# A change to a kernel

A Trainium2 kernel in raw Bass. Each change is traced through the code before it is run; then its result is given, and at the end why.

## The inputs

From the reference program:

~~~python
D_MODEL = 2048
BATCH = 1
SEQ = 256
DEPTH = 2
DEC_BATCH = 8
DEC_SEQ = 4
PAST_LEN = 2048
PAGE_SIZE = 128
N_MIXERS = 2
N_HG = (DEPTH + 1) // 2
N_GLA = DEPTH // 2
HG_KEY = 128
HG_HEADS = D_MODEL // HG_KEY
HG_VAL = D_MODEL // HG_HEADS
HG_DIM = HG_HEADS * HG_KEY
GLA_HEADS = 4
GLA_KEY_DIM = D_MODEL // 2
GLA_VAL_DIM = D_MODEL
GLA_KEY = GLA_KEY_DIM // GLA_HEADS
GLA_VAL = GLA_VAL_DIM // GLA_HEADS
GLA_RANK = 16
GLA_GATE_NORM = 16.0
GLA_IN = 2 * GLA_KEY_DIM + 2 * GLA_VAL_DIM + GLA_RANK
D_FF = 4 * D_MODEL
CHUNK = 64
ALPHA = (2.0 * DEPTH) ** 0.25
BETA = (8.0 * DEPTH) ** -0.25
EPS = 1e-5
kernel_name = "hgrn2_gla_adaln_deepnorm_step"
_drawn_inputs = setup_inputs
def setup_inputs(seed: int = 0) -> dict:
    key = jax.random.key(seed)
    ks = jax.random.split(key, 32)
    nrm = lambda k, shape, s: jax.random.normal(k, shape, jnp.float32) * s
    d_sc = D_MODEL ** -0.5
    hg_w_in = jnp.concatenate([
        nrm(ks[0], (N_HG, D_MODEL, HG_DIM), d_sc),
        nrm(ks[1], (N_HG, D_MODEL, HG_DIM), d_sc),
        nrm(ks[2], (N_HG, D_MODEL, HG_DIM), d_sc * BETA),
        nrm(ks[3], (N_HG, D_MODEL, HG_DIM), d_sc)], -1)
    gla_w_in = jnp.concatenate([
        nrm(ks[4], (N_GLA, D_MODEL, GLA_KEY_DIM), d_sc),
        nrm(ks[5], (N_GLA, D_MODEL, GLA_KEY_DIM), d_sc),
        nrm(ks[6], (N_GLA, D_MODEL, GLA_VAL_DIM), d_sc * BETA),
        nrm(ks[7], (N_GLA, D_MODEL, GLA_VAL_DIM), d_sc),
        nrm(ks[8], (N_GLA, D_MODEL, GLA_RANK), d_sc)], -1)
    return {
        "x_prompt": nrm(ks[9], (BATCH, SEQ, D_MODEL), 1.0),
        "x_sample": nrm(ks[10], (DEC_BATCH, DEC_SEQ, D_MODEL), 1.0),
        "state_hgrn": nrm(ks[11], (N_HG, DEC_BATCH, HG_HEADS, HG_KEY, HG_VAL), 0.5),
        "state_gla": nrm(ks[12], (N_GLA, DEC_BATCH, GLA_HEADS, GLA_KEY, GLA_VAL), 0.5),
        "c_prompt": nrm(ks[13], (BATCH, D_MODEL), 1.0),
        "c_sample": nrm(ks[14], (DEC_BATCH, D_MODEL), 1.0),
        "w_ada": nrm(ks[15], (DEPTH, D_MODEL, 6 * D_MODEL), d_sc * 0.5),
        "b_ada": nrm(ks[16], (DEPTH, 6 * D_MODEL), 0.02),
        "ln_w": 1.0 + nrm(ks[17], (DEPTH, 2, D_MODEL), 0.02),
        "ln_b": nrm(ks[18], (DEPTH, 2, D_MODEL), 0.02),
        "hg_w_in": hg_w_in,
        "hg_lb_raw": nrm(ks[19], (N_HG, HG_DIM), 0.5),
        "hg_norm_w": 1.0 + nrm(ks[20], (N_HG, HG_DIM), 0.02),
        "hg_w_out": nrm(ks[21], (N_HG, HG_DIM, D_MODEL), HG_DIM ** -0.5 * BETA),
        "gla_w_in": gla_w_in,
        "gla_w_gk2": nrm(ks[22], (N_GLA, GLA_RANK, GLA_KEY_DIM), GLA_RANK ** -0.5),
        "gla_b_gk": nrm(ks[23], (N_GLA, GLA_KEY_DIM), 0.1),
        "gla_norm_w": 1.0 + nrm(ks[24], (N_GLA, GLA_VAL_DIM), 0.02),
        "gla_w_out": nrm(ks[25], (N_GLA, GLA_VAL_DIM, D_MODEL), GLA_VAL_DIM ** -0.5 * BETA),
        "w_up": nrm(ks[26], (DEPTH, D_MODEL, D_FF), d_sc),
        "w_down": nrm(ks[27], (DEPTH, D_FF, D_MODEL), D_FF ** -0.5 * BETA),
    }
def setup_inputs(seed=0):
    import zlib
    import numpy as np
    out = dict(_drawn_inputs(seed))
    spreads = {}
    factors = {'hg_norm_w': 8.0, 'gla_norm_w': 8.0}
    for name, (base, spread) in spreads.items():
        noise = np.random.default_rng([zlib.crc32(name.encode()), seed]).standard_normal(out[name].shape)
        drawn = base * np.exp(spread * noise) if base else spread * noise
        out[name] = __import__('jax').numpy.asarray(drawn.astype(out[name].dtype))
    for name, factor in factors.items():
        out[name] = (out[name] * factor).astype(out[name].dtype)
    return out
~~~

## The kernel

This version passes the check below. Parts that the changes do not touch are left out, as marked.

~~~python
import numpy as np
import concourse.bass as bass
from concourse import mybir
F32 = mybir.dt.float32
F32R = mybir.dt.float32r
U8 = mybir.dt.uint8
ALU = mybir.AluOpType
ACT = mybir.ActivationFunctionType
P = 128
D = 2048
KB = D // P
TP, NB, TB = 256, 8, 4
TS = NB * TB
T = TP + TS
NSEQ = 1 + NB
DEPTH = 2
# ... lines 17 to 19 left out
GLA_HEADS, GLA_K, GLA_V, GLA_RANK = 4, 256, 512, 16
# ... lines 21 to 29 left out
    def __init__(self, before, iters, steps, ada=None, emptied_by="", lead=0, opening=None, first=0):
        self.first = first
        self.before, self.iters, self.steps, self.lead = before, iters, steps, lead
        self.emptied_by = emptied_by
        self.emptied0 = {e: before.emptied0[e] + before.iters * before.emptied_by.count(e) if before else 0 for e in "AV"}
        self.ada = ada or {}
# ... lines 36 to 49 left out
        self.a0 = before.a0 + before.lead + before.iters * before.n_ada if before else 0
# ... lines 51 to 53 left out
        self.opening = opening or order[:AHEAD] + [("lead", i) for i in range(lead)] + order[AHEAD:]
        self.opening_place = {item: pos for pos, item in enumerate(self.opening)}
        assert len(self.opening) == lead + self.per
    def items(self, n):
        return self.opening if isinstance(n, int) and n == self.first else self.order
# ... lines 59 to 63 left out
        return sum(count for t, count in self.ada.items() if t < s)
# ... lines 65 to 94 left out
        st, at = self, at - RING
# ... lines 96 to 107 left out
        return kind, st.a0 + i if kind == "lead" else st.ada_tile(n, i)
HG_FIRST = [(p, t) for t in range(4) for p in range(3)] + [(3, t) for t in range(4)]
def lead_tiles(chunk, first=0, last=KB):
    return [("lead", KB * chunk + i) for i in range(first, last)]
def first_weights(first, last):
    return [("w", g) for g in range(first, last)]
# ... lines 114 to 118 left out
PAIRED = [(0, 0), (1, 0), (0, 1), (1, 1), (0, 2), (1, 2), (0, 3), (1, 3)]
# ... lines 120 to 133 stand in the diff
ADA_HG, ADA_HGO, ADA_HGO2, ADA_LN0, ADA_MLP0, ADA_LOW = 5, 13, 14, 15, 16, 20
# ... lines 135 to 143 left out
class Memory:
    def __init__(self, nc):
# ... lines 146 to 156 stand in the diff
        return t
# ... lines 158 to 167 left out
def build_program(nc, A):
    mem = Memory(nc)
# ... lines 170 to 177 left out
    ident = mem.put("ident", [P, P])
    ones = mem.put("ones", [P, P])
# ... lines 180 to 183 left out
    lnv = mem.put("lnv", [P, 2, DEPTH, 2, KB])
    vec = mem.put("vec", [P, 56])
# ... lines 186 to 196 left out
    rstd = mem.put("rstd", [P, T])
# ... lines 198 to 201 left out
    o_buf = mem.put("o_buf", [P, KB, T], at=act0)
# ... lines 203 to 207 left out
    ln = mem.scratch([(act0, half)], [("ln.h", [P, 2, 4, T]), ("ln.ada", [P, 256])])
    mlp_b = mem.scratch([(act1, end)], [("mlp.r", [P, 2, 2, T]), ("mlp.ada", [P, 512]), ("mlp.sq", [P, KB, T]), ("mlp.ds", [P, T])])
    common = lambda m: [(f"{m}.x", [P, 2, 2, T]), (f"{m}.q", [P, 2, T]), (f"{m}.k", [P, 2, T]),
# ... lines 211 to 229 stand in the diff
    sems = {}
    def S(name):
        if name not in sems:
            sems[name] = nc.alloc_semaphore(name)
        return sems[name]
# ... lines 235 to 256 left out
    ln_sum, ln_mean, ln_centered = S("ln_sum"), S("ln_mean"), S("ln_centered")
# ... lines 258 to 264 stand in the diff
    act_base = {2: 0, 5: 8 * MLP0.iters}
    def mixer(m, loads, stores, own):
        names = ("gate_log gates_ready silu_soft silu_lin silu_exp exp_ready sums_ready "
                 "level_ready level_done level_read kd_exp kd_ready turned turned_read s_turned "
                 "s_turned_read s_split s_masked o_done o_read summed rstd_ready o_ready "
                 "att_set att_spread ps_done ps_read ps_stored ss_done ss_read or_done or_read qz_set sel_set").split() + own.split()
        return {name: S(f"{m}_{name}") for name in names} | {
# ... lines 272 to 278 stand in the diff
        return slice(start, start + size) if isinstance(start, int) else bass.ds(start, size)
    def weights(w, row, col):
        return w[cols(row, 512), :].rearrange("(k p) n -> p k n", p=P)[:, :, cols(col)]
    def halves(t, L, second):
        m = 1 << (L - 1)
        if L <= 2:
            v = t.rearrange("p h t -> p (h t)").rearrange("p (b c) -> p b c", c=2 * m)
# ... lines 286 to 291 stand in the diff
        return v.to_broadcast([*v.shape[:-1], m])
# ... lines 293 to 302 left out
    def panel(st, p, n=2):
        return main[:, st.bank(p):st.bank(p) + n, 0:T]
# ... lines 305 to 310 left out
    def in_register(engine, *values):
# ... lines 312 to 317 stand in the diff
        engine.wait_ge(M["ps_stored"], 16 * prompt)
# ... lines 319 to 326 left out
    def _(sp):
        for dst, src in ((ident[:, :], A["const_ident"]), (boot["c"][0:1, :], A["c_prompt"]),
                         (boot["c"][1:NSEQ, :], A["c_sample"])):
            sp.dma_start(dst, src).then_inc(c_loaded, 16)
        for dst, src in ((boot["x"][:, 0, :], A["x_prompt"][0, 0:P, :]), (boot["x"][:, 1, :], A["x_prompt"][0, P:TP, :]),
                         (boot["x"][0:TS, 2, :], A["x_sample"].rearrange("b t d -> (b t) d"))):
# ... lines 333 to 391 left out
        run(HG, hg_tile, written_out=2)
# ... lines 393 to 396 left out
        run(GLO, out_tile(gla_out, GLO_ORDER))
# ... lines 398 to 403 stand in the diff
        mm, turn = nc.tensor.matmul, nc.tensor.transpose
# ... lines 405 to 423 left out
        def ada(st, n, i, kb, bank, col, first, kind="a"):
            slot, count = st.ring(n, kind, i)
# ... lines 426 to 430 left out
        def ada_turn(count, places, src):
            pe.wait_ge(ada_copied, count)
            for i, place in enumerate(places):
                last = turn(place, src[:, i * P:(i + 1) * P], ident[:, :])
# ... lines 435 to 445 stand in the diff
                   tile_position=(0, 32 * j))
# ... lines 447 to 530 left out
        def near_scores(bank, at, lhs, rhs, c, L, start=True, stop=True):
            step = 1 if L <= 5 else 2
            for j in range(0, 4, step):
                k = c + 32 * j
                last = mm(bank[32 * j:32 * j + 32, at:at + 32], lhs[:, k:k + 32],
                          rhs[:, k:k + 32] if L <= 5 else rhs[:, k + 32:k + 64], start=start, stop=stop,
                          skip_group_check=True, tile_position=(0, 32 * j))
# ... lines 538 to 572 left out
        def hg_turn(pn, h):
# ... lines 574 to 579 left out
            for j, (src, t) in enumerate([("v", 0), ("v", 1), ("k", 0), ("k", 1)]):
                src = hg["v"] if src == "v" else hg["x"][:, 1]
                last = turn(b6[:, j * P:(j + 1) * P], src[:, h, t * P:(t + 1) * P], ident[:, :])
# ... lines 583 to 591 stand in the diff
            pe.wait_ge(H["qz_set"], 1)
# ... lines 593 to 602 left out
        def hg_out_head(pn, h):
# ... lines 604 to 610 left out
            else:
                pe.wait_ge(H["o_read"], 2 * pn + 1)
            tm, att = hg["tm"], hg["att"]
# ... lines 614 to 620 stand in the diff
        def hg_sum(pn, h):
            pe.wait_ge(H["o_read"], 2 * pn + h + 1)
            if h == 0:
# ... lines 624 to 630 stand in the diff
# ... lines 631 to 793 left out
        def mlp(st, event, with_ada):
            for n in range(st.iters):
                for s in range(64):
# ... lines 797 to 812 left out
# ... lines 813 to 819 stand in the diff
                        first = st.first_ada(batch)
# ... lines 821 to 832 left out
        def gl_level(n, L, prev):
# ... lines 834 to 836 left out
            if L == 0:
                pe.wait_ge(panel_read["A"], GLA.emptied(n, 1)[1])
                if prev:
                    pe.wait_ge(G["ss_read"], 8 * n)
                    pe.wait_ge(G["o_read"], 4 * n)
            else:
                pe.wait_ge(G["level_ready"], 8 * n + L)
            if L == 1 and prev:
                pe.wait_ge(G["rstd_ready"], n)
# ... lines 846 to 863 left out
        def gl_gate(n, j, prev):
            if j == 0:
                if prev:
                    pe.wait_ge(G["ps_read"], 2 * n)
                else:
                    pe.wait_ge(G["low_read"], 1)
                pe.wait_ge(G["gk2_loaded"], 16 * (n + 1))
            else:
                pe.wait_ge(G["gk_read"], 2 * n + 1)
            mm(b6[:, 0:T], gl["gk2"][:, j, :], gl["low"][:, :],
               start=True, stop=True).then_inc(G["gk_done"], 1)
        def gl_turn_v(n, t):
            if t == 0:
                pe.wait_ge(panel_read["A"], GLA.emptied(n, 3)[1])
                pe.wait_ge(G["level_read"], 9 * n + 3)
                pe.wait_ge(mod_ready, ADA_LOW)
# ... lines 880 to 882 left out
            last.then_inc(G["turned"], 1)
# ... lines 884 to 890 stand in the diff
            pe.wait_ge(G["level_read"], 9 * n + 8)
            for t in range(2):
                for j in range(2):
                    last = turn(b5[:, (2 * t + j) * P:(2 * t + j + 1) * P], gl["x"][:, 1, j, t * P:(t + 1) * P],
                                ident[:, :])
# ... lines 896 to 902 stand in the diff
# ... lines 903 to 909 left out
        def gl_read_out(n, q):
# ... lines 911 to 915 left out
            for b in range(2):
                for j in range(2):
                    g = 32 * (2 * b + j)
                    last = mm(b7[g:g + 32, :], gl_qw[:, j, b, 32 * q:32 * q + 32],
                              gl["s0"][:, (2 * q + b) % 4, j, :], start=q == 0, stop=q == 3, skip_group_check=True,
                              tile_position=(0, g))
# ... lines 922 to 933 left out
        def gl_sample_out(n):
# ... lines 935 to 941 stand in the diff
            for v in range(4):
                last = mm(b6[:, 32 * v:32 * v + 32], gl_os[:, v * P:(v + 1) * P],
                          gl["sel"][:, :, :, :].rearrange("p q b t -> p (q b t)"), start=False, stop=v == 3,
                          skip_group_check=True)
            last.then_inc(G["oi_done"], 1)
        def gl_out_block(n, v):
# ... lines 948 to 950 left out
            if v == 1:
                pe.wait_ge(G["oi_read"], n + 1)
            if v >= 2:
                pe.wait_ge(G["o_read"], 4 * n + v - 1)
            mm(bank[:, 0:TP], gl["vt"][:, 0, v * P:(v + 1) * P], gl["att"][:, 0:2, :].rearrange("p a t -> p (a t)"),
               start=True, stop=False, skip_group_check=True)
# ... lines 957 to 967 stand in the diff
# ... lines 968 to 973 left out
                if s == 6:
                    pe.wait_ge(*((G["gk_read"], 2 * n + 2) if own else (G["ps_read"], 2 * pn + 2)))
# ... lines 976 to 982 stand in the diff
                    gl_gate(n, 0, prev)
# ... lines 984 to 1002 left out
# ... lines 1003 to 1017 stand in the diff
                gemm(GL0, 0, g, p, t, a_hi, a_lo, blocks=(1,), between=between, banks=(b5, b5))
# ... lines 1019 to 1026 left out
        layer_norm(2)
# ... lines 1028 to 1041 stand in the diff
        tally = Tally(act, act_step)
        step = tally.step
        F = nc.scalar.activation
        def cast(st, n, g):
            slot, count = st.ring(n, "w", g)
            act.wait_ge(raw_loaded[slot], 16 * count)
# ... lines 1048 to 1089 left out
        for dst, src in boots:
# ... lines 1091 to 1117 left out
        for dst, src in [(boot["masks"][32 * j:32 * j + 32], A["const_masks"][0:32, 0:6, 0:32]) for j in range(4)] + [
                (bmask[:, :], A["const_bmask"])]:
# ... lines 1120 to 1167 left out
        def hg_ada_copy(used, count, bank=b5):
# ... lines 1169 to 1178 left out
        def hg_read_out(pn):
            act.wait_ge(H["or_done"], pn + 1)
            F(hg["os"][:, :], b4[:, 0:P], ACT.Copy).then_inc(H["or_read"], 1)
        def hg_out(pn, h):
            act.wait_ge(H["o_done"], 2 * pn + h + 1)
# ... lines 1184 to 1190 stand in the diff
            head_rstd(H, 2 * pn + h + 1, b6, P)
        def hg_prompt_state(pn):
            act.wait_ge(H["ps_done"], pn + 1)
            F(hg["sp"].rearrange("p h v -> p (h v)"), b4[:, 0:256], ACT.Copy).then_inc(H["ps_read"], 1)
# ... lines 1195 to 1215 left out
        def hg_step(n, s, own, prev):
# ... lines 1217 to 1243 left out
            if own:
# ... lines 1245 to 1255 left out
                elif s == 9:
# ... lines 1257 to 1262 stand in the diff
        def hg_iteration(n, last_n=False):
# ... lines 1264 to 1273 left out
        def hg_opening():
# ... lines 1275 to 1280 left out
            hg_bounded_gate(0)
# ... lines 1282 to 1287 stand in the diff
            for L in range(1, 7):
# ... lines 1289 to 1305 left out
        def out_projection(st, tail):
            for s in range(32):
                cast(st, 0, s + AHEAD)
# ... lines 1309 to 1315 stand in the diff
            act.wait_ge(ada_used, HGO.ada_tile(0, used))
            act.wait_ge(ada_turned, count - 1)
            F(hg["ada"][:, 0:256], bank[:, 0:256], ACT.Copy).then_inc(ada_copied, 1)
# ... lines 1319 to 1365 left out
        def filler_copy(used, count, to):
            act.wait_ge(ada_used, used)
            act.wait_ge(ada_turned, count - 1)
            F(to, b6[:, 0:256], ACT.Copy).then_inc(ada_copied, 1)
# ... lines 1370 to 1441 left out
        def gl_step(n, s, own, prev):
            pn = n - 1
            if prev:
# ... lines 1445 to 1462 left out
                for v, at in enumerate((6, 7, 8, 9)):
                    if s == at:
                        act.wait_ge(G["o_done"], 4 * pn + v + 1)
                        F(o_buf[:, cols(4 * pn + v, 1), 0:TP].rearrange("p a t -> p (a t)"), (b7, b6)[v % 2][:, 0:TP],
                          ACT.Copy).then_inc(G["o_read"], 1)
                if s == 9:
# ... lines 1469 to 1475 stand in the diff
                    if prev:
                        act.wait_ge(G["gk_done"], 2 * n)
                    act.dma_start(gl["gk2"][P - GLA_RANK:P], A["gla_w_gk2"][0].rearrange("r (a c) -> r a c", c=P)
                                  [:, cols(2 * n, 2), :]).then_inc(G["gk2_loaded"], 16)
# ... lines 1480 to 1484 left out
                if s == 5:
# ... lines 1486 to 1488 left out
                    F(gl["q"][:, :, :], panel(GLA, 0), ACT.Copy, scale=GLA_K ** -0.5).then_inc(panel_read["A"], 1)
                elif s == 8:
                    panel_done(GLA, n, 7)
                    F(gl["k"][:, :, :], panel(GLA, 1), ACT.Copy).then_inc(panel_read["A"], 1)
# ... lines 1493 to 1498 stand in the diff
                    silu_soft(G, gl["g"][:, 0:2, :], panel(GLA, 4))
# ... lines 1500 to 1505 left out
                if s == 18:
                    for t in range(2):
                        act.wait_ge(G["turned"], 3 * n + t + 1)
                        F(gl["vt"][:, t, :], (b6, b7)[t][:, :], ACT.Copy).then_inc(G["turned_read"], 1)
                elif s == 19:
                    key_exp(G, gl, n)
                elif s == 20:
# ... lines 1513 to 1521 stand in the diff
                        act.wait_ge(G["ps_stored"], 32 * n)
                    gl_state_copy(n, 0)
        def gl_iteration(n, prev, last_n=False):
            for s in range(24):
# ... lines 1526 to 1532 stand in the diff
            silu_soft(G, gl["g"][:, 2:4, :], panel(GLA, 5))
        def gk_copy(n, j):
            act.wait_ge(G["gk_done"], 2 * n + j + 1)
            F(gl["x"][:, 0, j], b6[:, 0:T], ACT.Identity, bias=vec[:, cols(48 + 2 * n + j, 1)]
              ).then_inc(G["gk_read"], 1)
        def gl_opening():
# ... lines 1539 to 1556 stand in the diff
                if g >= 12:
# ... lines 1558 to 1567 left out
        out_projection(GLO, lambda s: gl_step(GLA_HEADS, s, False, True))
# ... lines 1569 to 1586 stand in the diff
        step = tally.step
        V = nc.vector
# ... lines 1589 to 1708 left out
            V.tensor_tensor(x, x, src, ALU.mult).then_inc(panel_read["V"], 1)
# ... lines 1710 to 1732 left out
                last = V.tensor_copy(hg["att"][:, :, 1, :], bank[:, 0:256].rearrange("p (h t) -> p h t", h=2))
            elif L == 7:
                last = V.tensor_copy(hg["att"][0:64, :, 0:3:2, 64:P],
                                     bank[0:64, 0:256].rearrange("p (h a t) -> p h a t", h=2, a=2))
# ... lines 1737 to 1739 left out
                    last = V.tensor_copy(hg["att"][g:g + 32, :, 0:3:2, g + 32:g + 64],
                                         bank[g:g + 32, 0:P].rearrange("p (h a t) -> p h a t", h=2, a=2))
# ... lines 1742 to 1749 left out
                last = V.tensor_copy(hg["att"][g, :, 0:3:2, g], hg["near"][g])
            last.then_inc(H["att_spread"], 1)
        def sample_split(M, count, parts):
            dve.wait_ge(M["s_turned_read"], count)
            for part, src in parts:
                last = V.tensor_tensor(part, src, part.bitcast(F32), ALU.subtract)
# ... lines 1756 to 1761 stand in the diff
# ... lines 1762 to 1765 left out
# ... lines 1766 to 1771 stand in the diff
# ... lines 1772 to 1802 left out
                V.tensor_tensor(hg["vsm"][:, h],
                                hg["ts"][:, h, :].bitcast(F32).unsqueeze(1).to_broadcast([96, NB, P]),
                                bmask[0:96, :].unsqueeze(2).to_broadcast([96, NB, P]), ALU.mult
                                ).then_inc(H["s_masked"], 1)
# ... lines 1807 to 1980 left out
        def out_projection(st, tail, e, layer):
            for s in range(32):
# ... lines 1983 to 1989 stand in the diff
# ... lines 1990 to 2153 left out
                last = V.tensor_copy(gl["att"][:, 1, :], bank[:, 0:P])
            elif L == 7:
                last = V.tensor_copy(gl["att"][0:64, 0:3:2, 64:P], bank[0:64, 0:P].rearrange("p (a t) -> p a t", a=2))
# ... lines 2157 to 2159 left out
                    last = V.tensor_copy(gl["att"][g:g + 32, 0:3:2, g + 32:g + 64],
                                         bank[g:g + 32, 0:64].rearrange("p (a t) -> p a t", a=2))
# ... lines 2162 to 2169 left out
                last = V.tensor_copy(gl["att"][g, 0:3:2, g], gl["near"][g])
# ... lines 2171 to 2185 left out
        def gl_gates(n, prev):
# ... lines 2187 to 2189 left out
            step(V.tensor_scalar(pre, pre, 1.0 / GATE_NORM, None, ALU.mult))
# ... lines 2191 to 2196 stand in the diff
                if s == 0:
                    silu_mul(G, 2 * pn + 2, gl["g"][:, 2:4, :], panel(GLA, 5), GLA, pn, 5)
                if s <= 6:
                    gl_state(pn, s + 1)
# ... lines 2201 to 2214 stand in the diff
                if s in (13, 15):
# ... lines 2216 to 2240 left out
                elif s == 23:
                    if prev:
# ... lines 2243 to 2248 stand in the diff
                    gl_step(n, s, True, prev)
# ... lines 2250 to 2266 left out
        def gl_opening():
            for g in range(6, len(GL_FIRST)):
# ... lines 2269 to 2271 left out
                    continue
# ... lines 2273 to 2281 stand in the diff
            silu_lin(G, 2, gl["g"][:, 2:4, :], panel(GLA, 5))
# ... lines 2283 to 2289 left out
        out_projection(GLO, lambda s: gl_step(GLA_HEADS, s, False, True), 4, 1)
# ... lines 2291 to 2301 stand in the diff
        nc.gpsimd.memset(eps[:, :], EPS).then_inc(boot_set, 1)
# ... lines 2303 to 2311 left out
        def step(instruction):
            nonlocal pool_steps
            pool_steps += 1
            instruction.then_inc(pool_step, 1)
            pool.wait_ge(pool_step, pool_steps)
        def feature_sum(i, before):
            for j in range(EARLY // 2):
                pool.wait_ge(z_done, before + j + 1)
                for kb in (2 * j, 2 * j + 1):
# ... lines 2321 to 2323 left out
                    add = nc.gpsimd.tensor_tensor(mu[:, :], first, z[:, kb, :], ALU.add)
# ... lines 2325 to 2346 left out
        feature_sum(2, z_before[GLO])
# ... lines 2348 to 2355 stand in the diff
    def step(self, instruction):
        self.count += 1
        instruction.then_inc(self.sem, 1)
        self.engine.wait_ge(self.sem, self.count + self.turn)
    def start(self, name):
        self.name, self.before = name, self.count
    def at(self, n, first):
        self.turn = n * STEPS[self.name] - first * STEPS[self.name]
    def end(self, iterations):
        assert self.count - self.before == STEPS[self.name], (self.name, self.count - self.before)
        self.count, self.turn = self.before + iterations * STEPS[self.name], 0
# ... lines 2367 to 2390 left out
    for name, shape in OUTPUTS:
# ... lines 2392 to 2395 left out
~~~

## The check

Each version is built for the chip and then run in the instruction-level simulator with its race detector on. The run must end, and the outputs must be finite and agree with the reference within bounds. A version can fail by a data race, a semaphore race, a deadlock, NaN or inf, wrong values, a read of memory that it has not written, or a refusal by the build. The simulator fills memory that was never written with NaN and refuses most reads of bytes that still belong to an earlier tile.

## Change 1, to the kernel above

~~~diff
--- before.py
+++ after.py
@@ -120,14 +120,14 @@
 MLP_OPENING = (first_weights(0, 3) + lead_tiles(0, 0, 8) + first_weights(3, 4) + lead_tiles(0, 8, 12) + first_weights(4, 5) +
                lead_tiles(0, 12) + first_weights(5, 6))
 for step in range(3, 64):
-    MLP_OPENING += [("a", i) for i in range(32) if step == max(6 * (i // 4), 3)] + first_weights(step + 3, min(step + 4, 64))
+    MLP_OPENING += [("a", i) for i in range(32) if step == max(12 * (i // 8), 8)] + first_weights(step + 3, min(step + 4, 64))
 HG = Stage(None, HG_PAIRS, 16, {3: 3, 4: 3, 5: 3, 6: 3, 7: 4}, "AVAV", lead=4 * KB, opening=HG_OPENING)
 HGO = Stage(HG, 1, 32, {0: 4, 1: 4, 2: 6, 3: 2, 11: 4, 13: 4, 15: 4, 17: 4}, emptied_by="V" * 8)
-MLP0 = Stage(HGO, 4, 64, {s: 4 for s in range(0, 48, 6)}, "A" * 8 + "V" * 8, lead=KB, opening=MLP_OPENING)
+MLP0 = Stage(HGO, 4, 64, {s: 8 for s in range(0, 48, 12)}, "A" * 8 + "V" * 8, lead=KB, opening=MLP_OPENING)
 LOW_PANEL = -1
 GL_FIRST = [(0, 0), (1, 0), (LOW_PANEL, 0), (0, 1), (1, 1), (LOW_PANEL, 1), (0, 2), (1, 2), (LOW_PANEL, 2),
             (LOW_PANEL, 3), (0, 3), (1, 3)] + [(p, t) for p in range(2, 6) for t in range(4)]
-GL0 = Stage(MLP0, 1, len(GL_FIRST), {0: 8, 3: 4, 6: 4}, emptied_by="AAAAVV")
+GL0 = Stage(MLP0, 1, len(GL_FIRST), {0: 8, 9: 8}, emptied_by="AAAAVV")
 GLA = Stage(GL0, GLA_HEADS - 1, 24, emptied_by="AAAAVV", first=1)
 GLO = Stage(GLA, 1, 32, emptied_by="V" * 8)
 MLP1 = Stage(GLO, 4, 64, emptied_by="A" * 8 + "V" * 8)
@@ -146,11 +146,13 @@
         self.nc = nc
         self.at = (nc.sbuf_base + 31) // 32 * 32
         self.top = nc.sbuf_usable_end
+        self.start = {}
     def put(self, name, shape, dtype=F32, at=None):
         size = int(np.prod(shape[1:])) * (1 if dtype == U8 else 4)
         size = (size + 31) // 32 * 32
         start = self.at if at is None else at
         assert start + size <= self.top, (name, start + size - self.top)
+        self.start[name] = start
         t = self.nc.alloc_sbuf_tensor_at(name, list(shape), dtype, offset=start)
         if at is None:
             self.at = start + size
@@ -211,19 +213,22 @@
                         (f"{m}.pre", [P, 2, T]), (f"{m}.suf", [P, 2, T]), (f"{m}.qd", [P, 2, TS]),
                         (f"{m}.dec", [P, 2, NB])]
     hg = mem.scratch([(half, act1), (act1, end)], common("hg") + [
-        ("hg.v", [P, 2, T]), ("hg.g", [P, 2, T]), ("hg.att", [P, 2, 3, P]), ("hg.near", [P, 2, 2, 32]), ("hg.atts", [64, 2, TS]),
-        ("hg.tm", [P, 2, 4, P]), ("hg.ts", [96, 4, P], F32R), ("hg.vsm", [96, 2, NB, P], F32R), ("hg.sq", [P, T]),
+        ("hg.v", [P, 2, T]), ("hg.g", [P, 2, T]), ("hg.att", [P, 2, 3, P]), ("hg.near", [P, 2, 2, 32]), ("hg.atts", [96, 2, TS]),
+        ("hg.tm", [P, 2, 4, P]), ("hg.ts", [96, 4, P], F32R), ("hg.vsm", [96, 2, NB, P], F32R), ("hg.sq", [P, 12 * TS]),
         ("hg.s0", [P, 2, NB, P]), ("hg.sp", [P, 2, P]), ("hg.ada", [P, 512]), ("hg.oh", [P, 4, T], F32R),
         ("hg.qz", [P, 2, 2, 4 * 36]), ("hg.os", [P, P]), ("hg.sel", [P, 2, NB // 2, 2, TB])])
     gl = mem.scratch([(mod_at, mod_at + 6 * KB * NSEQ * 4), (c_t_at, rstd_at),
                       (b_ada_at, b_ada_at + DEPTH * 6 * KB * 4), (half, act1), (act1, end)],
                      [("gl.sp", [P, GLA_V]), ("gl.low", [P, T])] + common("gl") + [
-        ("gl.v", [P, 4, T]), ("gl.g", [P, 4, T]), ("gl.att", [P, 3, P]), ("gl.near", [P, 2, 32]), ("gl.atts", [64, TS]),
+        ("gl.v", [P, 4, T]), ("gl.g", [P, 4, T]), ("gl.att", [P, 3, P]), ("gl.near", [P, 2, 32]), ("gl.atts", [96, TS]),
         ("gl.vt", [P, 2, GLA_V]), ("gl.kt", [P, 2, 2, P]), ("gl.vs", [96, GLA_V], F32R), ("gl.ks", [96, 2, P], F32R),
         ("gl.ksm", [96, 2, 2, P], F32R), ("gl.s0", [P, 4, 2, GLA_V]), ("gl.s1", [P, 2, 2, GLA_V]), ("gl.gk2", [P, 2, P]), ("gl.sel", [P, NB // 2, 2, TB])])
     gl_qz = gl["suf"][:, :, :].rearrange("p j t -> p (j t)").rearrange("p (j b q c) -> p j b q c", j=2, b=2, c=36)
     gl_qw = gl["suf"][:, :, :].rearrange("p j t -> p (j t)").rearrange("p (j b c) -> p j b c", j=2, b=2)
     gl_os = gl["v"][:, :, :].rearrange("p v t -> p (v t)")[:, 0:GLA_V]
+    gl_sk = mem.put("gl_sk", [P, 2, 3, TS], at=mem.start["gl_kt"])
+    gl_sv = mem.put("gl_sv", [P, 4, 3, TS], at=mem.start["gl_ksm"])
+    hg_s3 = hg["sq"][:, :].rearrange("p (a c t) -> p a c t", a=4, c=3)
     yout = mem.scratch([(act0, act1)], [("yout.y", [P, 3, D])])["y"]
     main = nc.alloc_psum_tensor("main", [P, 4, 512], F32)
     b4, b5, b6, b7 = (nc.alloc_psum_tensor(f"bank{i}", [P, 512], F32) for i in (4, 5, 6, 7))
@@ -258,7 +263,9 @@
     ln_parts, ln_parts_out = S("ln_parts"), S("ln_parts_out")
     half_done, ln_dsum, ln_delta, ln_spread = S("half_done"), S("ln_dsum"), S("ln_delta"), S("ln_spread")
     ln_squared, ln_var, ln_rstd, ln_scaled = S("ln_squared"), S("ln_var"), S("ln_rstd"), S("ln_scaled")
-    y_turned, y_read, y_stored = S("y_turned"), S("y_read"), S("y_stored")
+    y_turned, y_stored = S("y_turned"), S("y_stored")
+    y_read = {"A": S("y_read_act"), "V": S("y_read_dve")}
+    y_last = S("y_last")
     y_ready = S("y_ready")
     h_terms = S("h_terms")
     z_before = {HGO: 0, MLP0: 7, GLO: 6 + 8 * MLP0.iters, MLP1: 13 + 8 * MLP0.iters}
@@ -272,7 +279,7 @@
             "s0_loaded": [S(f"{m}_s0_loaded{i}") for i in range(loads)],
             "s_stored": [S(f"{m}_s_stored{i}") for i in range(stores)]}
     H = mixer("hg", 2, 2, "gate_lin gate_mix gate_soft k_ready")
-    G = mixer("gl", 4, 2, "oi_done oi_read squared low_read gk_done gk_read gk2_loaded gk2_set")
+    G = mixer("gl", 4, 2, "oi_done oi_read squared sq_summed low_read gk_done gk_read gk2_loaded gk2_set")
     w_ada, w_up, w_down = A["w_ada"], A["w_up"], A["w_down"]
     hg_in, hg_out, gla_in, gla_out = A["hg_w_in"][0], A["hg_w_out"][0], A["gla_w_in"][0], A["gla_w_out"][0]
     def cols(start, size=256):
@@ -286,6 +293,8 @@
             return v[:, :, m:] if second else v[:, :, :m]
         v = t[:, :, 0:TP].rearrange("p h (b c) -> p h b c", c=2 * m)
         return v[:, :, :, m:] if second else v[:, :, :, :m]
+    def threefold(v):
+        return v.unsqueeze(2).to_broadcast([P, v.shape[1], 3, TS])
     def last_of(v):
         m = v.shape[-1]
         v = v[:, :, m - 1:m] if len(v.shape) == 3 else v[:, :, :, m - 1:m]
@@ -312,6 +321,19 @@
         for value in values:
             if not isinstance(value, int):
                 engine.compute_val(value)
+    def y_bank(g):
+        return main[:, g % 8] if g % 8 < 4 else (b4, b5, b6, b7)[g % 8 - 4]
+    def y_copied(g):
+        for engine, copies in Y_COPIES.items():
+            if g in copies:
+                return engine, copies.index(g) + 1
+    def y_piece(g):
+        c, i = divmod(g, 3)
+        return yout[0:P if i < 2 else TS, i, c * 512:(c + 1) * 512]
+    ys = A["y_prompt"][0, 0:P, :], A["y_prompt"][0, P:TP, :], A["y_sample"].rearrange("b t d -> (b t) d")
+    def y_out(g):
+        c, i = divmod(g, 3)
+        return ys[i][:, c * 512:(c + 1) * 512]
     def mixer_stored(engine, M, per_slot, prompt):
         for stored in M["s_stored"]:
             engine.wait_ge(stored, 16 * per_slot)
@@ -398,6 +420,10 @@
         run(MLP1, mlp_tile(1))
         mixer_stored(sp, H, HG_PAIRS, HG_PAIRS)
         mixer_stored(sp, G, GLA_HEADS * NB // 2, GLA_HEADS * 2)
+        for g in Y_STORES:
+            engine, count = y_copied(g)
+            sp.wait_ge(y_read[engine], count)
+            sp.dma_start(y_out(g), y_piece(g)).then_inc(y_stored, 16)
         sp.wait_ge(y_stored, 16 * 12)
     @block.tensor
     def _(pe):
@@ -435,11 +461,8 @@
             last.then_inc(ada_turned, 1)
         pe.wait_ge(c_loaded, 16 * 3)
         groups = 0
-        def turn_samples(bank, at, src, copies=3):
-            for j in range(copies):
-                last = mm(bank[32 * j:32 * j + 32, at:at + P], src, ident[:, :], start=True, stop=True,
-                          skip_group_check=True, tile_position=(0, 32 * j))
-            return last
+        def turn_samples(bank, at, src):
+            return turn(bank[0:96, at:at + P], src.rearrange("p c t -> p (c t)"), ident[:, :])
         def sample_scores(at, lhs, rhs, start=True, stop=True):
             for j in range(2):
                 mm(b6[32 * j:32 * j + 32, at:at + 32], lhs, rhs, start=start, stop=stop, skip_group_check=True,
@@ -583,9 +606,8 @@
             last.then_inc(H["turned"], 1)
         def hg_sample_turn(pn):
             pe.wait_ge(mod_ready, 5 + pn)
-            for j, (src, h) in enumerate([("v", 0), ("v", 1), ("k", 0), ("k", 1)]):
-                src = hg["v"] if src == "v" else hg["x"][:, 1]
-                last = turn_samples(b7, j * P, src[:, h, TP:T])
+            for j in range(4):
+                last = turn_samples(b7, j * P, hg_s3[:, j])
             last.then_inc(H["s_turned"], 1)
         def hg_read_out(pn):
             pe.wait_ge(H["kd_ready"], pn + 1)
@@ -614,7 +636,7 @@
             mm(b7[:, 0:TP], tm[:, h, 0, :], att[:, h, 0:2, :].rearrange("p a t -> p (a t)"), start=True, stop=False,
                skip_group_check=True)
             mm(b7[:, P:TP], tm[:, h, 1, :], att[:, h, 2, :], start=False, stop=False, skip_group_check=True)
-            mm(b7[:, TP:T], hg["ts"][0:64, h, :].bitcast(F32), hg["atts"][:, h, :], start=False, stop=False,
+            mm(b7[:, TP:T], hg["ts"][:, h, :].bitcast(F32), hg["atts"][:, h, :], start=False, stop=False,
                skip_group_check=True)
             mm(b7[:, TP:T], hg["os"][:, :], hg["sel"][:, h].rearrange("p q b t -> p (q b t)"), start=False, stop=True,
                skip_group_check=True).then_inc(H["o_done"], 1)
@@ -624,7 +646,7 @@
                 pe.wait_ge(H["turned_read"], 2 * pn + 2)
             else:
                 pe.wait_ge(H["rstd_ready"], 2 * pn + 1)
-            mm(b6[:, 0:T], ones[:, :], hg["sq"][:, :], start=True, stop=True).then_inc(H["summed"], 1)
+            mm(b6[:, 0:T], ones[:, :], hg["sq"][:, 0:T], start=True, stop=True).then_inc(H["summed"], 1)
         def hg_prompt_state(pn):
             pe.wait_ge(H["turned_read"], 2 * pn + 2)
             for h in range(2):
@@ -813,7 +835,7 @@
                     if with_ada and n == 0 and s == 5:
                         pe.wait_ge(mod_ready, ADA_LN0 - 1)
                         ada_turn(ADA_LN0, [b7[:, 0:P], b7[:, P:2 * P]], mlp_b["ada"])
-                    batch = (0 if s == 3 else None if s == 0 else s) if n == 0 else s
+                    batch = (0 if s == 8 else None if s == 0 else s) if n == 0 else s
                     if with_ada and batch in st.ada:
                         if s == 0:
                             pe.wait_ge(mod_ready, ADA_MLP0 - 1 + n)
@@ -884,7 +906,7 @@
         def gl_turn_vs(n):
             pe.wait_ge(G["turned_read"], 3 * n + 1)
             for j in range(4):
-                last = turn_samples(b6, j * P, gl["v"][:, j, TP:T])
+                last = turn_samples(b6, j * P, gl_sv[:, j])
             last.then_inc(G["s_turned"], 1)
         def gl_turn_k(n):
             pe.wait_ge(G["kd_ready"], n + 1)
@@ -896,7 +918,7 @@
             last.then_inc(G["turned"], 1)
             pe.wait_ge(G["turned_read"], 3 * n + 2)
             for j in range(2):
-                last = turn_samples(b7, j * P, gl["x"][:, 1, j, TP:T])
+                last = turn_samples(b7, j * P, gl_sk[:, j])
             last.then_inc(G["s_turned"], 1)
         def gl_prompt_state(n, j):
             if j == 0:
@@ -935,7 +957,7 @@
             pe.wait_ge(G["s_split"], 2 * n + 2)
             pe.wait_ge(G["level_read"], 9 * n + 3)
             for v in range(4):
-                mm(b6[:, 32 * v:32 * v + 32], gl["vs"][0:64, v * P:(v + 1) * P].bitcast(F32), gl["atts"][:, :], start=v == 0,
+                mm(b6[:, 32 * v:32 * v + 32], gl["vs"][:, v * P:(v + 1) * P].bitcast(F32), gl["atts"][:, :], start=v == 0,
                    stop=False, skip_group_check=True)
             pe.wait_ge(G["or_read"], n + 1)
             pe.wait_ge(G["sel_set"], 1)
@@ -957,11 +979,9 @@
             mm(bank[:, P:TP], gl["vt"][:, 1, v * P:(v + 1) * P], gl["att"][:, 2, :], start=False, stop=True,
                skip_group_check=True).then_inc(G["o_done"], 1)
         def gl_sum(n):
-            pe.wait_ge(G["squared"], n + 1)
+            pe.wait_ge(G["sq_summed"], n + 1)
             pe.wait_ge(G["ss_read"], 8 * n + 8)
-            for v in range(4):
-                last = mm(b5[:, 0:T], ones[:, :], gl["v"][:, v, :], start=v == 0, stop=v == 3)
-            last.then_inc(G["summed"], 1)
+            mm(b5[:, 0:T], ones[:, :], gl["v"][:, 0, :], start=True, stop=True).then_inc(G["summed"], 1)
         def gl_step(n, s, own, prev):
             pn = n - 1
             if prev:
@@ -976,7 +996,7 @@
                     gl_sample_out(pn)
                 if 6 <= s <= 9:
                     gl_out_block(pn, s - 6)
-                if s == 10:
+                if s == 11:
                     gl_sum(pn)
             if own:
                 if s == 2:
@@ -1003,15 +1023,15 @@
         def gl_first(g):
             if g >= 12:
                 gl_step(0, g - 4, True, False)
-            elif g >= 10:
-                gl_gate(0, g - 10, False)
+            if g in (11, 12):
+                gl_gate(0, g - 11, False)
         for g, (p, t) in enumerate(GL_FIRST):
-            if g in (3, 6):
+            if g == 9:
                 first = GL0.first_ada(g)
                 ln1_ada(first, first + GL0.ada[g])
             if g in (3, 6, 9):
                 pe.wait_ge(a_ready, a_at(3, t))
-            if g == 9:
+            if g == 11:
                 ada_turn(ADA_LOW, [b7[:, 0:P], b7[:, P:2 * P]], ln["ada"])
             between = first_chunk(3) if g == 0 else lambda: gl_first(g)
             if p == LOW_PANEL:
@@ -1028,14 +1048,18 @@
         mlp(MLP1, 5, False)
         layer_norm(3)
         for c in range(4):
-            pe.wait_ge(y_ready, c + 1)
+            if c < 3:
+                pe.wait_ge(y_ready, c + 1)
+            else:
+                pe.wait_ge(y_last, 1)
             for i in range(3):
                 g = 3 * c + i
                 r = P if i < 2 else TS
-                if g >= 4:
-                    pe.wait_ge(y_read, g - 3)
+                if g >= 8:
+                    engine, count = y_copied(g - 8)
+                    pe.wait_ge(y_read[engine], count)
                 for j in range(4):
-                    last = turn(main[0:r, g % 4, j * P:(j + 1) * P], z[:, 4 * c + j, i * P:i * P + r], ident[:, :])
+                    last = turn(y_bank(g)[0:r, j * P:(j + 1) * P], z[:, 4 * c + j, i * P:i * P + r], ident[:, :])
                 last.then_inc(y_turned, 1)
     @block.scalar
     def _(act):
@@ -1184,7 +1208,7 @@
             if h == 1:
                 act.wait_ge(H["summed"], 2 * pn + 1)
             F(o_buf[:, cols(2 * pn + h, 1), :].rearrange("p a t -> p (a t)"), b7[:, 0:T], ACT.Copy)
-            F(hg["sq"][:, :], b7[:, 0:T], ACT.Square).then_inc(H["o_read"], 1)
+            F(hg["sq"][:, 0:T], b7[:, 0:T], ACT.Square).then_inc(H["o_read"], 1)
         def hg_rstd(pn, h):
             if h == 1:
                 act.wait_ge(H["o_ready"], 2 * pn + 1)
@@ -1257,6 +1281,7 @@
                     silu_exp(H, 2 * n + 1, hg["q"][:, :, :])
                 elif s == 12:
                     panel_done(HG, n, 11)
+                    F(hg_s3[:, 0:2], threefold(panel(HG, 2)[:, :, TP:T]), ACT.Copy)
                     F(hg["v"][:, :, :], panel(HG, 2), ACT.Copy).then_inc(panel_read["A"], 1)
                 if s >= 10:
                     level_exp(H, hg, n, s - 9)
@@ -1282,6 +1307,8 @@
             cast(HG, 0, 14)
             silu_exp(H, 1, hg["q"][:, :, :])
             panel_done(HG, 0, HG_FIRST.index((2, 3)))
+            for h, bank in enumerate((b4, b5)):
+                F(hg_s3[:, h], bank[:, TP:T].unsqueeze(1).to_broadcast([P, 3, TS]), ACT.Copy)
             F(hg["v"][:, 0, :], b4[:, 0:T], ACT.Copy)
             F(hg["v"][:, 1, :], b5[:, 0:T], ACT.Copy).then_inc(panel_read["A"], 1)
             cast(HG, 0, 15)
@@ -1309,7 +1336,7 @@
                 for x in ((2 * s, 2 * s + 1) if s < 5 else (10, 11, 12, 13) if s == 5 else ()):
                     tail(x)
                 if s == 5:
-                    act.wait_ge(G["o_ready"], GLA_HEADS)
+                    act.wait_ge(G["o_ready"], 4 * GLA_HEADS)
                     split_o(3)
                 early_squares(2, s)
         def hgo_ada_copy(bank, used, count):
@@ -1469,7 +1496,7 @@
                     act.wait_ge(G["att_set"], 1)
                     act.wait_ge(G["o_read"], 4 * pn + 4)
                     F(gl["v"][:, :, :], o_buf[:, cols(4 * pn, 4), :], ACT.Square).then_inc(G["squared"], 1)
-                if s == 10:
+                if s == 11:
                     head_rstd(G, pn + 1, b5, GLA_V)
             if own:
                 if s == 0:
@@ -1493,6 +1520,7 @@
                 elif s in (12, 16):
                     j = (s - 12) // 4
                     panel_done(GLA, n, s - 1)
+                    F(gl_sv[:, 2 * j:2 * j + 2], threefold(panel(GLA, 2 + j)[:, :, TP:T]), ACT.Copy)
                     F(gl["v"][:, 2 * j:2 * j + 2, :], panel(GLA, 2 + j), ACT.Copy).then_inc(panel_read["A"], 1)
                 elif s == 20:
                     panel_done(GLA, n, 19)
@@ -1513,9 +1541,8 @@
                     act.wait_ge(G["s_turned"], 2 * n + 1)
                     F(gl["vs"][:, :], b6[0:96, :], ACT.Copy).then_inc(G["s_turned_read"], 1)
                 elif s == 21:
-                    act.wait_ge(G["turned"], 3 * n + 3)
+                    act.wait_ge(G["s_turned"], 2 * n + 2)
                     F(gl["kt"].rearrange("p t j c -> p (t j c)"), b5[:, :], ACT.Copy).then_inc(G["turned_read"], 1)
-                    act.wait_ge(G["s_turned"], 2 * n + 2)
                     F(gl["ks"].rearrange("p j c -> p (j c)"), b7[0:96, 0:256], ACT.Copy).then_inc(G["s_turned_read"], 1)
                 elif s == 23:
                     if prev:
@@ -1526,7 +1553,7 @@
                 cast(GLA, n, s + AHEAD)
                 gl_step(n, s, True, prev)
                 if last_n and s >= 21:
-                    act.wait_ge(G["o_ready"], GLA_HEADS - 1)
+                    act.wait_ge(G["o_ready"], 4 * GLA_HEADS - 4)
                     panel_done(GLA, n, s - 1)
                     split_o(s - 21)
             panel_done(GLA, n, 23)
@@ -1539,18 +1566,19 @@
             for g in range(6, len(GL_FIRST)):
                 cast(GL0, 0, g + AHEAD)
                 if g == 8:
-                    filler_copy(GL0.a0 + KB, ADA_LOW, ln["ada"][:, :])
                     act.wait_ge(G["gk2_set"], 1)
                     act.dma_start(gl["gk2"][P - GLA_RANK:P], A["gla_w_gk2"][0].rearrange("r (a c) -> r a c", c=P)
                                   [:, 0:2, :]).then_inc(G["gk2_loaded"], 16)
                 elif g == 10:
+                    filler_copy(GL0.a0 + KB, ADA_LOW, ln["ada"][:, :])
                     panel_done(GL0, 0, 9)
                     F(gl["low"][:, :], b5[:, 0:T], ACT.Copy).then_inc(G["low_read"], 1)
                 elif g == 11:
                     panel_done(GL0, 0, 10)
                     F(gl["q"][:, :, :], panel(GLA, 0), ACT.Copy, scale=GLA_K ** -0.5).then_inc(panel_read["A"], 1)
+                elif g == 12:
                     gk_copy(0, 0)
-                elif g == 12:
+                elif g == 13:
                     gk_copy(0, 1)
                     act.wait_ge(G["gk_read"], 2)
                     gate_soft(G, gl, 0)
@@ -1569,18 +1597,28 @@
         layer_norm(2, 5, MLP1)
         mlp_stage(MLP1, 5, False)
         layer_norm(3, None)
-        for c in range(4):
+        def y_affine(c):
             act.wait_ge(ln_scaled, 5 * 3 + c + 1)
             for kb in range(4 * c, 4 * c + 4):
                 last = F(z[:, kb, :], z[:, kb, :], ACT.Identity, scale=lnv[:, 0, 1, 1, kb:kb + 1],
                          bias=lnv[:, 1, 1, 1, kb:kb + 1])
             last.then_inc(y_ready, 1)
-        ys = A["y_prompt"][0, 0:P, :], A["y_prompt"][0, P:TP, :], A["y_sample"].rearrange("b t d -> (b t) d")
-        for c in range(4):
-            for i in range(3):
-                r = P if i < 2 else TS
-                act.wait_ge(y_read, 3 * c + i + 1)
-                act.dma_start(ys[i][:, c * 512:(c + 1) * 512], yout[0:r, i, c * 512:(c + 1) * 512]).then_inc(y_stored, 16)
+        def y_copy(first, last):
+            for g in Y_COPIES["A"][first:last]:
+                act.wait_ge(y_turned, g + 1)
+                F(y_piece(g), y_bank(g)[0:P if g % 3 < 2 else TS, :], ACT.Copy).then_inc(y_read["A"], 1)
+        y_affine(0)
+        y_copy(0, 1)
+        y_affine(1)
+        y_copy(1, 3)
+        y_affine(2)
+        y_copy(3, 7)
+        for g in (5, 8):
+            act.wait_ge(y_read["A"], y_copied(g)[1])
+            act.dma_start(y_out(g), y_piece(g)).then_inc(y_stored, 16)
+        y_copy(7, 8)
+        act.wait_ge(y_read["A"], 8)
+        act.dma_start(y_out(11), y_piece(11)).then_inc(y_stored, 16)
     @block.vector
     def _(dve):
         tally = Tally(dve, dve_step)
@@ -1756,6 +1794,7 @@
             last.then_inc(M["s_split"], 1)
         def hg_key_mul(n):
             dve.wait_ge(H["kd_exp"], n + 1)
+            step(V.tensor_tensor(hg_s3[:, 2:4], threefold(hg["x"][:, 1, :, TP:T]), threefold(hg["k"][:, :, TP:T]), ALU.mult))
             V.tensor_tensor(hg["x"][:, 1], hg["x"][:, 1], hg["k"][:, :, :], ALU.mult)
             dve.wait_ge(H["qz_set"], 1)
             for h in range(2):
@@ -1766,6 +1805,7 @@
         def gl_key_mul(n):
             dve.wait_ge(G["kd_exp"], n + 1)
             V.memset(gl["suf"][:, :, :], 0.0).then_inc(G["qz_set"], 1)
+            step(V.tensor_tensor(gl_sk[:, :], threefold(gl["x"][:, 1, :, TP:T]), threefold(gl["k"][:, :, TP:T]), ALU.mult))
             V.tensor_tensor(gl["x"][:, 1], gl["x"][:, 1], gl["k"][:, :, :], ALU.mult)
             dve.wait_ge(G["qz_set"], n + 1)
             for j in range(2):
@@ -1983,7 +2023,7 @@
                 split(st, 0, s + AHEAD)
                 if s == 1:
                     low_part(e, 2, o_buf[:, 8:12, :])
-                for x in ((2 * s, 2 * s + 1) if s < 5 else (10, 11, 12, 13) if s == 5 else ()):
+                for x in ((2 * s, 2 * s + 1) if s < 5 else range(10, 18) if s == 5 else ()):
                     tail(x)
                 if s == 5:
                     low_part(e, 3, o_buf[:, 12:16, :])
@@ -2191,6 +2231,14 @@
             if prev:
                 dve.wait_ge(G["or_done"], n)
             V.memset(gl["suf"][:, :, :], 0.0).then_inc(G["gates_ready"], 1)
+        def gl_rstd_mul(pn):
+            dve.wait_ge(G["rstd_ready"], pn + 1)
+            o = o_buf[:, cols(4 * pn, 4), :]
+            step(V.tensor_tensor(o, o, rstd[:, :].unsqueeze(1).to_broadcast([P, 4, T]), ALU.mult))
+        def gl_scale(pn, v):
+            o = o_buf[:, cols(4 * pn + v, 1), :].rearrange("p a t -> p (a t)")
+            V.scalar_tensor_tensor(out=o, in0=o, scalar=vec[:, cols(2 * KB + 4 * pn + v, 1)],
+                                   in1=gl["g"][:, v], op0=ALU.mult, op1=ALU.mult).then_inc(G["o_ready"], 1)
         def gl_step(n, s, own, prev):
             pn = n - 1
             if prev:
@@ -2201,14 +2249,9 @@
                 if s <= 5:
                     gl_mask(pn, s + 2)
                 if s == 10:
-                    dve.wait_ge(G["rstd_ready"], pn + 1)
-                    o = o_buf[:, cols(4 * pn, 4), :]
-                    step(V.tensor_tensor(o, o, rstd[:, :].unsqueeze(1).to_broadcast([P, 4, T]), ALU.mult))
-                    for v in range(4):
-                        o = o_buf[:, cols(4 * pn + v, 1), :].rearrange("p a t -> p (a t)")
-                        last = V.scalar_tensor_tensor(out=o, in0=o, scalar=vec[:, cols(2 * KB + 4 * pn + v, 1)],
-                                                      in1=gl["g"][:, v], op0=ALU.mult, op1=ALU.mult)
-                    last.then_inc(G["o_ready"], 1)
+                    dve.wait_ge(G["squared"], pn + 1)
+                    step(V.tensor_tensor(gl["v"][:, 0:2, :], gl["v"][:, 0:2, :], gl["v"][:, 2:4, :], ALU.add))
+                    V.tensor_tensor(gl["v"][:, 0, :], gl["v"][:, 0, :], gl["v"][:, 1, :], ALU.add).then_inc(G["sq_summed"], 1)
             if own:
                 if s == 6:
                     gl_gates(n, prev)
@@ -2243,6 +2286,11 @@
                         for stored in G["s_stored"]:
                             dve.wait_ge(stored, 64 * n)
                     gl_state(n, 0)
+            if prev:
+                if s == 13:
+                    gl_rstd_mul(pn)
+                elif 14 <= s <= 17:
+                    gl_scale(pn, s - 14)
         def gl_iteration(n, prev, last_n=False):
             for s in range(24):
                 if s in (11, 12):
@@ -2273,9 +2321,9 @@
                 split(GL0, 0, g + AHEAD)
                 if g == 8:
                     gl_sets()
-                elif g == 10:
+                elif g == 12:
                     mod_update(1, 88, 1, ADA_LOW, [b7])
-                elif g == 13:
+                elif g == 14:
                     gl_gates(0, False)
                 if g >= 13:
                     gl_step(0, g - 4, True, False)
@@ -2291,11 +2339,14 @@
         layer_norm(2, 5, MLP1)
         mlp_stage(MLP1, 5, 1, False, "mlp1_dve")
         layer_norm(3, None)
-        for g in range(12):
-            c, i = divmod(g, 3)
-            r = P if i < 2 else TS
+        dve.wait_ge(ln_scaled, 5 * 3 + 4)
+        for kb in range(12, 16):
+            last = V.tensor_scalar(z[:, kb, :], z[:, kb, :], lnv[:, 0, 1, 1, kb:kb + 1], lnv[:, 1, 1, 1, kb:kb + 1],
+                                   ALU.mult, ALU.add)
+        last.then_inc(y_last, 1)
+        for g in Y_COPIES["V"]:
             dve.wait_ge(y_turned, g + 1)
-            V.tensor_copy(yout[0:r, i, c * 512:(c + 1) * 512], main[0:r, g % 4, :]).then_inc(y_read, 1)
+            V.tensor_copy(y_piece(g), y_bank(g)[0:P if g % 3 < 2 else TS, :]).then_inc(y_read["V"], 1)
     @block.gpsimd
     def _(pool):
         nc.gpsimd.memset(ones[:, :], 1.0)
@@ -2348,8 +2399,10 @@
         affine(2)
         feature_sum(3, z_before[MLP1] + 8 * (MLP1.iters - 1))
     block.__exit__(None, None, None)
-STEPS = {"hg_act": 9, "hg_dve": 6, "gl_act": 7, "gl_dve": 3, "mlp0_dve": 8, "mlp1_dve": 8}
+STEPS = {"hg_act": 9, "hg_dve": 7, "gl_act": 7, "gl_dve": 5, "mlp0_dve": 8, "mlp1_dve": 8}
 BOOT_LOADS = 8
+Y_COPIES = {"A": [0, 1, 2, 3, 4, 5, 8, 11], "V": [6, 7, 9, 10]}
+Y_STORES = [0, 1, 2, 3, 4, 6, 7, 9, 10]
 class Tally:
     def __init__(self, engine, sem):
         self.engine, self.sem, self.count, self.turn = engine, sem, 0, 0
~~~

### Trace

1. Hunks in order.
- `MLP_OPENING`, `MLP0`, `GL0`: ada tiles go in batches of 8.
- `Memory.start` records each `put` offset.
- `hg.atts` and `gl.atts` go from 64 to 96 partitions, `hg.sq` from 288 to 384 floats; `gl_sk`, `gl_sv` and `hg_s3` are new views.
- `y_read` is split by engine; `y_last`, `sq_summed`, `threefold` and the `y_*` helpers are new.
- SP issues nine y stores.
- PE: `turn_samples` becomes one transpose, the sample matmuls have K=96, the sums change, the GL0 opening shifts, and y uses eight banks.
- ACT: threefold copies, `o_ready` counts times four, `s_turned` moved before the `kt` write, opening shifts, y split.
- DVE: threefold multiplies, `sq_summed`, spread `gl_rstd_mul` and `gl_scale`, last y affine, four y copies.
- `STEPS`: 6 to 7 and 3 to 5.

2. Ada batches. `max(12 * (i // 8), 8)` puts tiles 0-7 at step 8, 8-15 at 12, 16-23 at 24 and 24-31 at 36. That is 32 items, so `assert len(self.opening) == lead + self.per` still holds. PE maps `s == 8` to batch 0 for n=0, and the keys are 0, 12, 24, 36, so consumption follows the opening. Later trips use s=0, 12, 24, 36. In both plans an iteration has 32 tiles. The ring constant is not printed, but bunches of 8 already stood in `GL0`'s `{0: 8`.

3. GL0 opening. Does `gl_gate(0, 0)` overwrite b6 before `filler_copy` reads it? PE ends the accumulation at g=9; ACT copies b6 at g=10; PE at g=11 runs `ada_turn(ADA_LOW, ...)`, which waits `ada_copied`, and only then the `between` with the gate. The copy therefore precedes the write. `low_read` comes from ACT g=10 after panel 9. Gate 1 at PE g=12 waits `gk_read` 1 from ACT g=12, which needs `gk_done` 1 from PE g=11. ACT g=13 copies gate 1 and starts `gate_soft`; DVE does `gl_gates` at 14 instead of 13. The printed waits make no cycle. Some `gl_step` lines in this span are left out.

4. New views in memory. `gl_sk` is 2*3*32*4 = 768 bytes over `kt` (2048). `gl_sv` is 4*3*32*4 = 1536 bytes over `ksm` (2*2*128*4 = 2048). Both fit. The keys `"gl_kt"` and `"gl_ksm"` depend on how `scratch` names its tensors, a line left out. `hg.sq` grows by 384 bytes; the total cannot be formed.

5. `gl_sv` life. ACT writes it at s=12 and 16. Could PE still be reading head n-1's `ksm`? PE's `gl_sum` waits `ss_read` 8n+8 for that head, and ACT's `head_rstd` at s=11 waits `summed`, so ACT reaches s=12 after the state matmuls. PE reads `gl_sv` after `turned_read` 3n+1, which ACT posts at s=18. DVE writes the new `ksm` from the split keys, which come after the second `s_turned_read`. Ordered at both ends.

6. `gl_sk` life. DVE writes it inside `step`, so it is complete before `x` is multiplied in place. The old `kt` serves the prompt state, and `ps_read` precedes. ACT's new `kt` write first waits `s_turned` 2n+2, the increment after PE's transposes of `gl_sk`. That moved wait closes the overlap.

7. `hg_s3` life. Slots 0-1 are floats 0-191, slots 2-3 are 192-383; squares use 0-287. ACT's squares for head pn are read by `hg_sum`, and `head_rstd` on ACT waits `summed`. Whether `hg_rstd(pn, 1)` precedes s=12 in `hg_step` is in left-out lines. The keys are written after `kd_exp`, later on ACT's queue. The next squares follow ACT's reading of `s_turned`.

8. Transposes. `hg_s3[:, j]` is [128, 3, 32], flattened to [128, 96]; the output is b7[0:96, 128 columns] in fp32, one 2 KiB bank in all for four. The TensorE page of the Trainium skill gives this as data times identity into PSUM, so the three copies land on rows 0-31, 32-63 and 64-95, as the three matmuls left them. `threefold(panel(...)[:, :, TP:T])` is [P, 2, 3, 32] with a zero step; input and output shapes agree. In the HG opening, b4 and b5 give [P, 3, 32] each.

9. K=96 matmuls. `hg["ts"][:, h, :]` has 96 written rows. Who writes `atts` rows 64-95? `sample_scores` still covers `for j in range(2)`, that is b6 rows 0-63. If rows 64-95 were unset, the matmul would read memory that was never written, which fails the check; if they held scores, values would be counted again. They must be zero, which needs a whole-tile memset ahead of `att_set`. Those lines are left out and unchanged, so this stays open: a whole-tile `[:, ...]` memset would cover the new rows by itself, while a full-slice write from b6[0:64] would no longer fit in shape.

10. Square sums. ACT squares at s=9, DVE at s=10 waits `squared`, adds pairs 0-1 and 2-3 within `step`, then adds 0 and 1 and posts `sq_summed`; PE at s=11 waits it. ACT overwrites `gl["v"]` at s=12, after `summed`. `gl_level` L=1 waits `rstd_ready`, so it must not come before PE's s=11; its step is left out.

11. Scaling. DVE reads `gl["g"][:, v]` at s=14-17. ACT overwrites g[0:2] at s=20 and g[2:4] after s=23. ACT's key step comes after levels whose DVE products follow steps 14 and 15, so the first half looks ordered; the exact level lines are left out. `o_ready` is 4 per head: ACT waits 16 in GLO, where DVE's `range(10, 18)` reaches the 17 that posts the last; at the last GLA trip it waits 12, three heads. The counts agree.

12. Steps. HG adds one (`hg_key_mul`): 7. GL adds one in `gl_key_mul` and one in the sums, and keeps the rstd one: 5. Both agree.

13. y. PE g=8 to 11 wait for copies 0 to 3, all ACT, counts 1 to 4. ACT copies 0, then 1 and 2, then 3, 4, 5, 8, after affine 0, 1, 2; g=8 needs `y_ready` 3, already posted. g=9 to 11 need `y_last`, from DVE before its copies. No cycle. Stores: SP nine, ACT 5, 8 and 11, so 12 and `16 * 12`. Each store waits the copy's count, e.g. g=8 waits A at 7. Banks of concurrent turns and copies differ.

14. Forecast: no printed line breaks. The riskiest new access is the K=96 read of `atts` rows 64-95, closed only if an unseen memset covers the tile; next is `hg_s3` against the squares, closed by `head_rstd`'s wait on `summed`. Among overlays, `act.wait_ge(G["s_turned"], 2 * n + 2)` closes `gl_sk`. A pass is the likelier result.

Verdict before the run: it passes the check (chance of passing: 66 in 100).

### Result

The version failed with a data race.

~~~text
PsumBankConflict: PSUM bank conflict (core 0): PE WRITE(bank6) and the earlier Activation READ(bank6) both use PSUM bank 6, partitions 0-31, and nothing orders them: the earlier instruction is Activation instruction #1067 and engine PE is only synchronized with Activation instructions through #1066.
Prior Instruction I-30527 : ACT Activation wait:S[gl_gk_done]>=2 out=[dt.float32@gl_x_114_set+288:[[1152, 128], [1, 288]]] in=[dt.float32@bank6_set:[[512, 128], [1, 288]], dt.float32@vec_62_set+49:[[56, 128], [1, 1]], 1, 0] func=ActivationFunctionType.Identity  update:S[gl_gk_read]++1
Current Instruction I-17988 :  PE Matmult wait:S[panel_read_act]>=50 out=[dt.float32@bank6_set:[[512, 32], [1, 32]]] in=[dt.float32@gl_q_118_set+256:[[576, 128], [1, 32]], dt.float32@gl_k_119_set+256:[[576, 128], [1, 32]]] start_tensor_calc=True stop_tensor_calc=False tile_size=(128, 32) tile_position=(0, 0) 
~~~

## Trying a fix

The message sets a PE write of bank 6, waiting `panel_read_act` >= 50, against Activation #1067, the read of b6 by `gk_copy(0, 1)`; PE is ordered only through #1066. The matmul multiplies sample columns of `gl["q"]` and `gl["k"]`: `gl_level` with L = 0, whose only printed wait without `prev` is on `panel_read`. The old opening ran `gk_copy(0, 1)` at ACT g=12, ahead of the k copy in that turn's `gl_step(0, 8)` (likely the fiftieth increment), so the count covered it. The change moved the copy to `elif g == 13:`, after the k copy. A repair must order level 0 after the second gate copy. A wait for `gk_read` 2 on PE does so and keeps the new opening; moving the copy back would undo that part.

~~~diff
--- before.py
+++ after.py
@@ -862,4 +862,6 @@
                     pe.wait_ge(G["ss_read"], 8 * n)
                     pe.wait_ge(G["o_read"], 4 * n)
+                else:
+                    pe.wait_ge(G["gk_read"], 2)
             else:
                 pe.wait_ge(G["level_ready"], 8 * n + L)
~~~

`gk_read` reaches 2 only when `gk_copy(0, 1)` has read b6, so level 0 can no longer overwrite that bank early. Its producer needs `gk_done` 2 from the gate that PE issued before this level, and no memory is added. A cycle through ACT's cast at g=13 looks unlikely. The larger risk is a second hidden fault: `atts` rows 64-95, the shifted `gl_gates`, or the new overlays, all reached later or resting on left-out lines. Chance of passing: 71 in 100.

The patched version passed the check.

The pass confirms that level 0 of head 0 lacked an order behind the second gate copy; the patched version was not run on a chip. The patch cures that race and keeps the new opening, holding PE's queue there until `gk_read` is 2. That ACT runs `gl_step(0, 8)` at g=12 is a guess: its call is left out. The worries over `atts` and the overlays did not fail the check, though no run isolated them.

## Why change 1 failed

The PSUM page of the Trainium skill gives the rule: two engines touching one bank and quadrant must be ordered. Before the change, ACT's queue likely supplied that order: the k copy came behind the second gate copy, so its increment vouched for both.

A chip could be harmed: scores may overwrite unread gate columns, and a collision raises an error and corrupts reads.

The trace in hindsight. Step 3 stopped short. It followed b6 from `filler_copy` to the first gate, and `gk_read` 1 between the gates, then concluded "The printed waits make no cycle", adding only that some `gl_step` lines are left out. It never asked who next writes b6 after gate 1, nor what that writer waits for. It noted that ACT copies gate 1 at g=13 without setting that beside `elif s == 8:`, which is g == 12 if ACT calls `gl_step(0, g - 4, ...)` as PE and DVE do.

The printed code had the pieces: `sample_scores` writes b6, and `gl_level` at L == 0 with `prev` false shows one wait, on `panel_read["A"]`. The printed PE wait on `gk_read` at `2 * n + 1` stands before gate 1, and the one at s == 6 belongs to `if prev:`.

Step 14's "no printed line breaks" is therefore false. The worry in step 9 over `atts` rows 64-95 did not fail: the patched version leaves those lines alone and passed.

To carry over. When a change moves a PSUM read later on one engine's queue, list the next access by another engine to that bank and its quadrants, and check that a wait ahead of that access, directly or through another engine, rests on an increment of the moved read itself or of a later compute instruction or drain of its engine; a wait on another copy protects only while that copy stays behind the read in the queue.
